# A change to a kernel

A Trainium2 kernel in Tile. Each change is traced through the code before it is run; then its result is given, and at the end why.

## The inputs

From the reference program:

~~~python
D_MODEL = 1024
BATCH = 1
SEQ = 2048
DEPTH = 1
DEC_BATCH = 1
DEC_SEQ = 64
PAST_LEN = 512
CHUNK = 64
D_PLE = 256
D_A = 1024
CONV_W = 3
H_B = 8
K_B = 128
V_B = 128
D_B = H_B * V_B
SPLIT_SIZES = (D_A, D_A, D_A, D_A, H_B * K_B, H_B * K_B, D_B, D_B, D_MODEL, D_MODEL)
N_IN = 4 * D_A + 2 * H_B * K_B + 2 * D_B + 2 * D_MODEL
EPS = 1e-6
QK_SCALE = K_B ** -0.5
kernel_name = 'hybrid_shortconv_hgrn2_stream_step'
_drawn_inputs = setup_inputs
def setup_inputs(seed: int = 0) -> dict:
    key = jax.random.key(seed)
    ks = jax.random.split(key, 20)
    nrm = jax.random.normal
    f32 = jnp.float32
    return {
        'x_prompt': nrm(ks[0], (BATCH, SEQ, D_MODEL), f32),
        'x_sample': nrm(ks[1], (DEC_BATCH, DEC_SEQ, D_MODEL), f32),
        'state_conv': nrm(ks[2], (DEPTH, DEC_BATCH, CONV_W - 1, D_A), f32),
        'state_hgrn': 0.5 * nrm(ks[3], (DEPTH, DEC_BATCH, H_B, K_B, V_B), f32),
        'p_prompt': nrm(ks[4], (DEPTH, BATCH, SEQ, D_PLE), f32),
        'p_sample': nrm(ks[5], (DEPTH, DEC_BATCH, DEC_SEQ, D_PLE), f32),
        'w_in': nrm(ks[6], (DEPTH, D_MODEL, N_IN), f32) * D_MODEL ** -0.5,
        'conv_w': nrm(ks[7], (DEPTH, CONV_W, D_A), f32) * CONV_W ** -0.5,
        'lb_raw': 0.1 * nrm(ks[8], (DEPTH + 1, H_B * K_B), f32),
        'g_pre': 1.0 + 0.05 * nrm(ks[9], (DEPTH, D_MODEL), f32),
        'g_onorm': 1.0 + 0.05 * nrm(ks[10], (DEPTH, D_B), f32),
        'w_a_out': nrm(ks[11], (DEPTH, D_A, D_MODEL), f32) * D_A ** -0.5,
        'w_b_out': nrm(ks[12], (DEPTH, D_B, D_MODEL), f32) * D_B ** -0.5,
        'w_o': nrm(ks[13], (DEPTH, D_MODEL, D_MODEL), f32) * D_MODEL ** -0.5,
        'g_post': 1.0 + 0.05 * nrm(ks[14], (DEPTH, D_MODEL), f32),
        'g_ple': 1.0 + 0.05 * nrm(ks[15], (DEPTH, D_MODEL), f32),
        'w_ple_gate': nrm(ks[16], (DEPTH, D_MODEL, D_MODEL), f32) * D_MODEL ** -0.5,
        'w_ple_proj': nrm(ks[17], (DEPTH, D_PLE, D_MODEL), f32) * D_PLE ** -0.5,
    }
def setup_inputs(seed=0):
    import zlib
    import numpy as np
    out = dict(_drawn_inputs(seed))
    spreads = {}
    factors = {'g_ple': 8.0}
    for name, (base, spread) in spreads.items():
        noise = np.random.default_rng([zlib.crc32(name.encode()), seed]).standard_normal(out[name].shape)
        drawn = base * np.exp(spread * noise) if base else spread * noise
        out[name] = __import__('jax').numpy.asarray(drawn.astype(out[name].dtype))
    for name, factor in factors.items():
        out[name] = (out[name] * factor).astype(out[name].dtype)
    return out
~~~

## The kernel

This version passes the check below. Lines that stand in the diff are not repeated here, as marked.

~~~python
# ... lines 1 to 4 stand in the diff
from concourse.masks import make_identity
from concourse._compat import with_exitstack
F32 = mybir.dt.float32
F32R = mybir.dt.float32r
I32 = mybir.dt.int32
AF = mybir.ActivationFunctionType
ALU = mybir.AluOpType
PSUM = bass.MemoryType.PSUM
P = 128
D = 1024
KB = D // P
NH = 8
CH = 64
SEQ = 2048
DEC = 64
TOK = SEQ + DEC
PLE = 256
EPS = 1e-6
QK_SCALE = 128 ** -0.5
VA, BA, CA, ZA, QQ, FF, IV, ZB, GA, GB = range(10)
W_A, W_B, W_O, W_G = 80, 88, 96, 104
# ... lines 26 to 53 stand in the diff
def hybrid_step(
    ctx: ExitStack,
    tc: tile.TileContext,
    x_tok: bass.AP,
    x_fm: bass.AP,
    p_fm: bass.AP,
    w_blk: bass.AP,
    w_ple: bass.AP,
    vecs: bass.AP,
    hist0: bass.AP,
    s0: bass.AP,
    y_fm: bass.AP,
    conv_p: bass.AP,
    conv_s: bass.AP,
    hgrn_p: bass.AP,
    hgrn_s: bass.AP,
):
# ... lines 71 to 83 stand in the diff
    uid = [0]
    def nm(s):
# ... lines 86 to 92 stand in the diff
    ident = const.tile([P, P], F32, tag="ident", name="ident")
    make_identity(nc, ident)
    ones = const.tile([P, 1], F32, tag="ones", name="ones")
    V.memset(ones, 1.0)
    mhalf = const.tile([P, 1], F32, tag="mhalf", name="mhalf")
    V.memset(mhalf, -0.5)
    caus = const.tile([P, P], I32, tag="caus", name="caus")
    tri = rt(P)
# ... lines 101 to 107 stand in the diff
    for i in range(2):
        t = const.tile([P, NT, P], F32, tag=f"att{i}", name=f"att{i}")
        V.memset(t, 0.0)
        atts.append(t)
    vec = const.tile([P, 9, KB], F32, tag="vec", name="vec")
    G.dma_start(vec, vecs)
    g_pre, g_on, g_post, g_ple = (vec[:, i, :] for i in range(4))
    cw = [vec[:, 4 + i, :] for i in range(3)]
    lb0, lb1 = vec[:, 7, :], vec[:, 8, :]
    lbt = const.tile([P, 4, KB], F32, tag="lbt", name="lbt")
    lb, omlb, nomlb = lbt[:, 0, :], lbt[:, 1, :], lbt[:, 2, :]
    tmp = lbt[:, 3, :]
    V.tensor_tensor(tmp, lb0, lb1, ALU.max)
    V.tensor_tensor(lb, lb0, tmp, ALU.subtract)
    V.tensor_tensor(omlb, lb1, tmp, ALU.subtract)
    A.activation(lb, lb, AF.Exp)
    A.activation(omlb, omlb, AF.Exp)
    V.tensor_tensor(tmp, lb, omlb, ALU.add)
    V.reciprocal(tmp, tmp)
    V.tensor_tensor(lb, lb, tmp, ALU.mult)
    V.tensor_scalar(omlb, lb, -1.0, 1.0, ALU.mult, ALU.add)
    V.tensor_scalar(nomlb, lb, 1.0, -1.0, ALU.mult, ALU.add)
    hist_p = const.tile([P, KB, 2], F32, tag="histp", name="hist_p")
# ... lines 131 to 137 stand in the diff
        else:
            V.tensor_copy(hi, src)
        (V if lo_eng == "dve" else G).tensor_tensor(lo, src, hi.bitcast(F32), ALU.subtract)
    def big_tile(slot):
        return big.tile([P, 2, KB, TB], F32R, tag=slot, name=nm(slot))
    def load_w(idx):
        parts = []
        for hf in range(2):
            raw = wp.tile([P, 4, P], F32, tag="raw", name=nm("raw"), bufs=3)
            SP.dma_start(raw, w_blk[idx, hf])
            hi = wp.tile([P, 4, P], F32R, tag="hi", name=nm("hi"))
            lo = wp.tile([P, 4, P], F32R, tag="lo", name=nm("lo"))
            with tc.high_priority():
# ... lines 151 to 157 stand in the diff
        hi, lo = w[k // 4]
        whi, wlo = hi[:, k % 4, :], lo[:, k % 4, :]
        T.matmul(ps, whi, act[:, 0, k, c], start=k == 0, stop=False)
        T.matmul(ps, whi, act[:, 1, k, c], start=False, stop=False)
        last[0] = T.matmul(ps, wlo, act[:, 0, k, c], start=False, stop=k == KB - 1).ins
    def gemm_ps(s):
        return psg.tile([P, 512], F32, tag="pg", name=nm("pg"))[:, : s["n"]]
    def cols_of(s):
        return slice(s["off"], s["off"] + s["n"])
    def gemm(idx, act, segs):
        w = load_w(idx)
        outs = []
        for s in segs:
            ps = gemm_ps(s)
# ... lines 172 to 177 stand in the diff
        pss = [gemm_ps(s) for _ in idxs]
        for ps, w in zip(pss, ws):
            for k in range(KB - 1):
                mm3(ps, w, act, k, cols_of(s))
        with placed():
            for ps, w in zip(pss, ws):
                mm3(ps, w, act, KB - 1, cols_of(s))
        return pss
    def tiles_of(n):
        return [(i, i * P, min(P, n - i * P)) for i in range((n + P - 1) // P)]
    def rstd_of(ms_ap, out_ap, scale):
        V.tensor_scalar(out_ap, ms_ap, scale, EPS, ALU.mult, ALU.add)
        shape = [out_ap.shape[0], out_ap.shape[1]]
        G.tensor_tensor(out_ap, out_ap, mhalf[: shape[0], :].to_broadcast(shape), ALU.pow)
    def spread(cols, n):
        pb = ps_attn()
        with placed():
            for i, o, ln in tiles_of(n):
# ... lines 196 to 204 stand in the diff
        with placed():
            for i, o, ln in tiles_of(n):
                T.matmul(pc[:ln, i : i + 1], acc[:, o : o + ln], ones, start=True, stop=True)
        nf = n // P
        if nf:
            rstd_of(pc[:, :nf], cols[:, :nf], 1.0 / D)
# ... lines 211 to 216 stand in the diff
            cols = small.tile([P, NT], F32, tag="cols", name=nm("cols"))
# ... lines 218 to 224 stand in the diff
                rstd_of(sc[:ln, 0:1], cols[:ln, i : i + 1], 1.0 / D)
            s["cols"] = cols
        yield
        for s in segs:
            n = s["n"]
# ... lines 230 to 503 stand in the diff
            evac(1, pss[1:])
            j0 = 2
# ... lines 506 to 526 stand in the diff
        rs = spread(cols, n)
        for j in range(KB):
# ... lines 529 to 566 stand in the diff
            yield
    def run(gen, n=None):
        got = None
        for i, got in enumerate(gen):
            if n is not None and i + 1 == n:
                break
# ... lines 573 to 635 stand in the diff
    import numpy as np
    import concourse.bacc as bacc
    from concourse.bass_utils import run_bass_kernel_spmd
    i = {k: np.asarray(v) for k, v in inputs.items()}
# ... lines 640 to 647 stand in the diff
    vecs = np.stack(rows).reshape(9, KB, P).transpose(2, 0, 1)
    arrays = dict(
        x_tok=x,
        x_fm=x.T,
        p_fm=p.T,
        w_blk=w,
        w_ple=blocked(i["w_ple_proj"][0]),
        vecs=vecs,
        hist0=i["state_conv"][0, 0].reshape(2, KB, P).transpose(2, 1, 0),
        s0=i["state_hgrn"][0, 0],
    )
    arrays = {k: np.ascontiguousarray(v) for k, v in arrays.items()}
    outs = dict(y_fm=(D, TOK), conv_p=(P, KB, 2), conv_s=(P, KB, 2), hgrn_p=(NH, P, P), hgrn_s=(NH, P, P))
    nc = bacc.Bacc("TRN2", target_bir_lowering=False, num_devices=1)
    args = {k: nc.dram_tensor(k, a.shape, mybir.dt.from_np(a.dtype), kind="ExternalInput").ap() for k, a in arrays.items()}
    args |= {k: nc.dram_tensor(k, s, F32, kind="ExternalOutput").ap() for k, s in outs.items()}
    with tile.TileContext(nc) as tc:
        hybrid_step(tc, **args)
    r = run_bass_kernel_spmd(nc, [arrays], core_ids=[0]).results[0]
# ... lines 667 to 670 stand in the diff
~~~

## The check

Each version is built for the chip and then run in the instruction-level simulator with its race detector on. The run must end, and the outputs must be finite and agree with the reference within bounds. A version can fail by a data race, a semaphore race, a deadlock, NaN or inf, wrong values, a read of memory that it has not written, or a refusal by the build. The simulator fills memory that was never written with NaN and refuses most reads of bytes that still belong to an earlier tile. Tile gives a tile its slot at its first write; tiles of one tag take their slots in the order in which the code first writes them, while other ready work may be reordered; a deadlock over slots is found when the kernel is built.

## Change 1, to the kernel above

~~~diff
--- before.py
+++ after.py
@@ -1,4 +1,5 @@
 from contextlib import ExitStack, nullcontext
+from functools import partial
 import concourse.bass as bass
 import concourse.tile as tile
 from concourse import mybir
@@ -26,28 +27,29 @@
 LEAD = (1, 1, 5, 1)
 REST = 3
 PRE = 5
-TAIL = (1, 1, 3, 1)
-BLOCKS = [[512], [512], [512], [320, 256]]
+RING = 13
+XB = 3
+TAIL = (1, 1, 4, 1)
+TAIL2 = (1, 1, 3, 1)
+CUT = 512
+BLOCKS = [[288, 288], [512], [512], [512]]
 def plan():
     out, t0 = [], 0
     for sizes in BLOCKS:
-        segs, off = [], 0
-        for n in sizes:
-            g, runs, o = [], [], 0
-            n_p = max(0, min(n, SEQ - t0))
-            while o < n_p:
-                ln = min(2 * CH, n_p - o)
-                g.append(dict(off=o, len=ln, sample=False, first=t0 + o == 0))
-                o += ln
-            if n_p:
-                runs.append((0, n_p, False))
-            if n > n_p:
-                g.append(dict(off=n_p, len=n - n_p, sample=True, first=False))
-                runs.append((n_p, n - n_p, True))
-            segs.append(dict(t0=t0, off=off, n=n, groups=g, runs=runs, last=t0 <= SEQ - 1 < t0 + n))
-            t0 += n
-            off += n
-        out.append(segs)
+        n = sum(sizes)
+        segs = [dict(t0=t0 + sum(sizes[:i]), off=sum(sizes[:i]), n=w) for i, w in enumerate(sizes)]
+        runs, groups = [], []
+        for lo, hi, sample in ((0, CUT, False), (CUT, CUT + DEC, True), (CUT + DEC, TOK, False)):
+            a, b = max(lo, t0) - t0, min(hi, t0 + n) - t0
+            if a < b:
+                runs.append((a, b - a, sample))
+                for o in range(a, b, 2 * CH):
+                    groups.append(dict(off=o, len=min(2 * CH, b - o), sample=sample, first=t0 + o == 0))
+        npair = sum(g["len"] == 2 * CH for g in groups)
+        assert all(g["len"] == 2 * CH for g in groups[:npair])
+        parts = [groups[i : i + 4] for i in range(0, npair, 4)] + [[g] for g in groups[npair:]]
+        out.append(dict(t0=t0, n=n, segs=segs, runs=runs, npair=npair, parts=parts, groups=groups, last=t0 + n == TOK))
+        t0 += n
     assert t0 == TOK
     return out
 @with_exitstack
@@ -71,13 +73,12 @@
     nc = tc.nc
     V, A, G, T, SP = nc.vector, nc.scalar, nc.gpsimd, nc.tensor, nc.sync
     blocks = plan()
-    TB = max(sum(s["n"] for s in b) for b in blocks)
-    NS = max(s["n"] for b in blocks for s in b)
-    NT = (NS + P - 1) // P
+    TB = max(b["n"] for b in blocks)
+    NT = 4
     const = ctx.enter_context(tc.tile_pool(name="const", bufs=1))
     big = ctx.enter_context(tc.tile_pool(name="big", bufs=1))
     wp = ctx.enter_context(tc.tile_pool(name="wp", bufs=4))
-    ring = ctx.enter_context(tc.tile_pool(name="ring", bufs=18))
+    ring = ctx.enter_context(tc.tile_pool(name="ring", bufs=RING))
     small = ctx.enter_context(tc.tile_pool(name="small", bufs=4))
     psg = ctx.enter_context(tc.tile_pool(name="psg", bufs=5, space=PSUM))
     psa = ctx.enter_context(tc.tile_pool(name="psa", bufs=3, space=PSUM))
@@ -86,7 +87,7 @@
         uid[0] += 1
         return f"{s}_{uid[0]}"
     def rt(n=None):
-        t = ring.tile([P, NS + 4], F32, tag="r", name=nm("r"))
+        t = ring.tile([P, TB + 4], F32, tag="r", name=nm("r"))
         return t if n is None else t[:, :n]
     def ps_attn():
         return psa.tile([P, 512], F32, tag="pa", name=nm("pa"))
@@ -101,7 +102,7 @@
     G.memset(tri, 1.0)
     G.affine_select(out=tri, in_=tri, pattern=[[1, P]], compare_op=ALU.is_ge, fill=0.0, base=0, channel_multiplier=-1)
     V.tensor_copy(caus, tri)
-    keep = const.tile([P, NS], F32, tag="keep", name="keep")
+    keep = const.tile([P, TB], F32, tag="keep", name="keep")
     V.memset(keep, 1.0)
     V.memset(keep.rearrange("p (c t) -> p c t", t=CH)[:, :, 0:1], 0.0)
     atts = []
@@ -131,7 +132,7 @@
     V.memset(hist_p, 0.0)
     hist_s = const.tile([P, KB, 2], F32, tag="hists", name="hist_s")
     G.dma_start(hist_s, hist0)
-    state = const.tile([P, NH, P], F32, tag="state", name="state")
+    states = [None] * NH
     def split(src, hi, lo, hi_eng="act", lo_eng="dve"):
         if hi_eng == "act":
             A.copy(hi, src)
@@ -151,7 +152,7 @@
                 split(raw, hi, lo)
             parts.append((hi, lo))
         return parts
-    last = [None]
+    last, hooks = [None], []
     def placed():
         return tc.issue_after(last[0]) if last[0] is not None else nullcontext()
     def mm3(ps, w, act, k, c):
@@ -172,6 +173,8 @@
             for k in range(KB):
                 mm3(ps, w, act, k, cols_of(s))
             outs.append(ps)
+            if hooks:
+                hooks.pop(0)()
         return outs
     def gemm_late(idxs, act, s):
         ws = [load_w(i) for i in idxs]
@@ -196,9 +199,7 @@
                 T.matmul(
                     pb[:, o : o + ln], cols[:ln, i : i + 1].to_broadcast([ln, P]), ident[:ln, :ln], start=True, stop=True
                 )
-        r = rt(n)
-        A.copy(r, pb[:, :n])
-        return r
+        return pb[:, :n]
     def col_rstd(acc, n):
         pc = ps_attn()
         cols = small.tile([P, NT], F32, tag="cols", name=nm("cols"))
@@ -211,6 +212,10 @@
         if n % P:
             rstd_of(pc[: n % P, nf : nf + 1], cols[: n % P, nf : nf + 1], 1.0 / D)
         return cols
+    def load_x(s, k):
+        t = ring.tile([P, 512], F32, tag="x", name=nm("x"), bufs=XB)[:, : s["n"]]
+        SP.dma_start(t, x_fm[k * P : (k + 1) * P, s["t0"] : s["t0"] + s["n"]])
+        return t
     def prenorm(segs, h):
         for s in segs:
             n = s["n"]
@@ -218,7 +223,7 @@
             for i, o, ln in tiles_of(n):
                 sc = small.tile([P, 2], F32, tag="ss2", name=nm("ss2"))
                 for hf in range(2):
-                    xt = wp.tile([P, 512], F32, tag="raw", name=nm("xt"), bufs=3)
+                    xt = rt(512)
                     SP.dma_start(xt[:ln], x_tok[s["t0"] + o : s["t0"] + o + ln, hf * 512 : hf * 512 + 512])
                     A.activation(xt[:ln], xt[:ln], AF.Square, accum_out=sc[:ln, hf : hf + 1])
                 V.tensor_tensor(sc[:ln, 0:1], sc[:ln, 0:1], sc[:ln, 1:2], ALU.add)
@@ -230,274 +235,229 @@
             rs = spread(s["cols"], n)
             c = slice(s["off"], s["off"] + n)
             for k in range(KB):
-                xk = rt(n)
-                SP.dma_start(xk, x_fm[k * P : (k + 1) * P, s["t0"] : s["t0"] + n])
+                xk = load_x(s, k)
                 V.scalar_tensor_tensor(xk, xk, g_pre[:, k : k + 1], rs, ALU.mult, ALU.mult)
                 split(xk, h[:, 0, k, c], h[:, 1, k, c])
                 yield
-    def path_a(segs, h, a, js):
-        for j in js:
-            p_c = gemm(CA * 8 + j, h, segs)
-            cs = []
-            for s, ps in zip(segs, p_c):
-                t = rt(s["n"])
-                A.copy(t, ps)
-                cs.append(t)
+    def path_a(bl, h, a):
+        segs, n = bl["segs"], bl["n"]
+        for j in range(KB):
+            ct = rt(n)
+            for s, ps in zip(segs, gemm(CA * 8 + j, h, segs)):
+                A.copy(ct[:, cols_of(s)], ps)
             yield
-            p_v = gemm(VA * 8 + j, h, segs)
-            cv = []
-            for s, ps, ct in zip(segs, p_v, cs):
-                u = rt()
-                pos = 0
-                conv = rt(s["n"])
-                for o, ln, smp in s["runs"]:
-                    hist = hist_s if smp else hist_p
-                    G.tensor_copy(u[:, pos : pos + 2], hist[:, j, :])
-                    V.tensor_tensor(u[:, pos + 2 : pos + 2 + ln], ps[:, o : o + ln], ct[:, o : o + ln], ALU.mult)
-                    G.tensor_copy(hist[:, j, :], u[:, pos + ln : pos + ln + 2])
-                    d = conv[:, o : o + ln]
-                    V.tensor_scalar(d, u[:, pos : pos + ln], cw[0][:, j : j + 1], None, ALU.mult)
-                    for w in (1, 2):
-                        V.scalar_tensor_tensor(d, u[:, pos + w : pos + w + ln], cw[w][:, j : j + 1], d, ALU.mult, ALU.add)
-                    pos += ln + 2
-                cv.append(conv)
+            u, conv = rt(), rt(n)
+            pos = [r[0] + 2 * i for i, r in enumerate(bl["runs"])]
+            hists = [hist_s if r[2] else hist_p for r in bl["runs"]]
+            for q, hist in zip(pos, hists):
+                G.tensor_copy(u[:, q : q + 2], hist[:, j, :])
+            for s, ps in zip(segs, gemm(VA * 8 + j, h, segs)):
+                for (o, ln, _), q in zip(bl["runs"], pos):
+                    lo, hi = max(o, s["off"]), min(o + ln, s["off"] + s["n"])
+                    if lo < hi:
+                        V.tensor_tensor(
+                            u[:, q + 2 + lo - o : q + 2 + hi - o], ps[:, lo - s["off"] : hi - s["off"]], ct[:, lo:hi], ALU.mult
+                        )
+            for (o, ln, _), q, hist in zip(bl["runs"], pos, hists):
+                d = conv[:, o : o + ln]
+                A.mul(d, u[:, q : q + ln], cw[0][:, j : j + 1])
+                for w in (1, 2):
+                    V.scalar_tensor_tensor(d, u[:, q + w : q + w + ln], cw[w][:, j : j + 1], d, ALU.mult, ALU.add)
+                G.tensor_copy(hist[:, j, :], u[:, q + ln : q + ln + 2])
             yield
-            p_z = gemm(ZA * 8 + j, h, segs)
-            zs = []
-            for s, ps in zip(segs, p_z):
-                t = rt(s["n"])
-                A.activation(t, ps, AF.Sigmoid)
-                V.tensor_tensor(t, ps, t, ALU.mult)
-                zs.append(t)
+            z = rt(n)
+            for s, ps in zip(segs, gemm(ZA * 8 + j, h, segs)):
+                A.activation(z[:, cols_of(s)], ps, AF.Sigmoid)
+                V.tensor_tensor(z[:, cols_of(s)], ps, z[:, cols_of(s)], ALU.mult)
             yield
-            p_b = gemm(BA * 8 + j, h, segs)
-            for s, ps, z, conv in zip(segs, p_b, zs, cv):
-                c = slice(s["off"], s["off"] + s["n"])
-                V.tensor_tensor(z, ps, z, ALU.mult)
-                V.tensor_tensor(conv, z, conv, ALU.mult)
-                split(conv, a[:, 0, j, c], a[:, 1, j, c])
+            for s, ps in zip(segs, gemm(BA * 8 + j, h, segs)):
+                V.tensor_tensor(z[:, cols_of(s)], ps, z[:, cols_of(s)], ALU.mult)
+            V.tensor_tensor(conv, z, conv, ALU.mult)
+            split(conv, a[:, 0, j, :n], a[:, 1, j, :n])
             yield
-    def gates(segs, h, idx):
-        sg = []
-        for s, ps in zip(segs, gemm(idx, h, segs)):
-            t = rt(s["n"])
+    def gates(bl, h, idx):
+        t = rt(bl["n"])
+        for s, ps in zip(bl["segs"], gemm(idx, h, bl["segs"])):
+            A.activation(t[:, cols_of(s)], ps, AF.Sigmoid)
+        return t
+    def chunks(t):
+        return t.rearrange("p (c t) -> p c t", t=CH)
+    def head_prep(bl, h, hd):
+        segs, n, npair = bl["segs"], bl["n"], bl["npair"]
+        nch, np1, np3 = n // CH, npair * P, npair * 3 * CH
+        sf, lg, b, eq = rt(n), rt(n), rt(n), rt(n)
+        for s, ps in zip(segs, gemm(FF * 8 + hd, h, segs)):
+            A.activation(sf[:, cols_of(s)], ps, AF.Sigmoid)
+        A.activation(lg, sf, AF.Ln, bias=lb[:, hd : hd + 1], scale=omlb[:, hd : hd + 1])
+        V.tensor_scalar(sf, sf, nomlb[:, hd : hd + 1], omlb[:, hd : hd + 1], ALU.mult, ALU.add)
+        V.tensor_tensor_scan(b, keep[:, :n], lg, 0.0, ALU.mult, ALU.add)
+        ref = chunks(b)[:, :, CH // 2 - 1 : CH // 2]
+        V.tensor_tensor(chunks(lg), chunks(b), ref.to_broadcast([P, nch, CH]), ALU.subtract)
+        qc = small.tile([P, 2, TB // CH], F32, tag="qc", name=nm("qc"))
+        f, r = qc[:, 0, :nch], qc[:, 1, :nch]
+        A.activation(r, ref.rearrange("p c o -> p (c o)"), AF.Exp)
+        A.activation(eq, lg, AF.Exp)
+        A.activation(lg, lg, AF.Exp, scale=-1.0)
+        V.tensor_tensor(f[:, 1:nch], r[:, 1:nch], chunks(eq)[:, : nch - 1, CH - 1], ALU.mult)
+        V.tensor_copy(f[:, 0:1], r[:, 0:1])
+        for g in bl["groups"]:
+            if g["sample"]:
+                c = g["off"] // CH
+                V.tensor_copy(f[:, c : c + 1], r[:, c : c + 1])
+        ke = ring.tile([P, TB // P * 3 * CH + CH], F32, tag="ke", name=nm("ke"), bufs=2)
+        ke4 = ke[:, :np3].rearrange("p (g c t) -> p g c t", c=3, t=CH)
+        f1, f2 = f[:, 0 : 2 * npair : 2], f[:, 1 : 2 * npair : 2]
+        def pairs(t):
+            return t[:, :np1].rearrange("p (g c t) -> p g c t", c=2, t=CH)
+        V.tensor_tensor(ke4[:, :, 0:3:2, :], pairs(sf), pairs(lg), ALU.mult)
+        V.tensor_tensor(ke4[:, :, 1, :], ke4[:, :, 0, :], f2.unsqueeze(2).to_broadcast([P, npair, CH]), ALU.mult)
+        V.tensor_tensor(f2, f2, f1, ALU.mult)
+        if n > np1:
+            V.tensor_tensor(ke[:, np3 : np3 + n - np1], sf[:, np1:n], lg[:, np1:n], ALU.mult)
+        yield
+        qe, qx = rt(n), rt(n)
+        for s, ps in zip(segs, gemm(QQ * 8 + hd, h, segs)):
+            t = qe[:, cols_of(s)]
             A.activation(t, ps, AF.Sigmoid)
-            sg.append(t)
-        return sg
-    def head_prep(segs, h, hd):
-        p_f = gemm(FF * 8 + hd, h, segs)
-        st = []
-        for s, ps in zip(segs, p_f):
-            n, nch = s["n"], s["n"] // CH
-            d = dict()
-            sf = rt(n)
-            A.activation(sf, ps, AF.Sigmoid)
-            lg = rt(n)
-            A.activation(lg, sf, AF.Ln, bias=lb[:, hd : hd + 1], scale=omlb[:, hd : hd + 1])
-            V.tensor_scalar(sf, sf, nomlb[:, hd : hd + 1], omlb[:, hd : hd + 1], ALU.mult, ALU.add)
-            b = rt(n)
-            V.tensor_tensor_scan(b, keep[:, :n], lg, 0.0, ALU.mult, ALU.add)
-            b3 = b.rearrange("p (c t) -> p c t", t=CH)
-            ref = b3[:, :, CH // 2 - 1 : CH // 2]
-            lg3 = lg.rearrange("p (c t) -> p c t", t=CH)
-            V.tensor_tensor(lg3, b3, ref.to_broadcast([P, nch, CH]), ALU.subtract)
-            qc = small.tile([P, 2, NS // CH], F32, tag="qc", name=nm("qc"))
-            r = qc[:, 1, :nch]
-            A.activation(r, ref.rearrange("p c o -> p (c o)"), AF.Exp)
-            eq = rt(n)
-            A.activation(eq, lg, AF.Exp)
-            A.activation(lg, lg, AF.Exp, scale=-1.0)
-            eq3 = eq.rearrange("p (c t) -> p c t", t=CH)
-            f = qc[:, 0, :nch]
-            if nch > 1:
-                V.tensor_tensor(f[:, 1:nch], r[:, 1:nch], eq3[:, : nch - 1, CH - 1], ALU.mult)
-            V.tensor_copy(f[:, 0:1], r[:, 0:1])
-            for g in s["groups"]:
-                if g["sample"] and g["off"]:
-                    c = g["off"] // CH
-                    V.tensor_copy(f[:, c : c + 1], r[:, c : c + 1])
-            npair = sum(g["len"] == P for g in s["groups"])
-            np3 = npair * 3 * CH
-            ke = ring.tile([P, NS // P * 3 * CH], F32, tag="ke", name=nm("ke"), bufs=2)
-            pr = slice(0, npair * P)
-            pair4 = lambda t: t[:, pr].rearrange("p (g c t) -> p g c t", c=2, t=CH)
-            ke4 = ke[:, :np3].rearrange("p (g c t) -> p g c t", c=3, t=CH)
-            if npair:
-                V.tensor_tensor(ke4[:, :, 0:3:2, :], pair4(sf), pair4(lg), ALU.mult)
-                f2 = f[:, 1 : 2 * npair : 2].unsqueeze(2)
-                V.tensor_tensor(ke4[:, :, 1, :], ke4[:, :, 0, :], f2.to_broadcast([P, npair, CH]), ALU.mult)
-                V.tensor_tensor(f[:, 1 : 2 * npair : 2], f[:, 1 : 2 * npair : 2], f[:, 0 : 2 * npair : 2], ALU.mult)
-            if n > npair * P:
-                V.tensor_tensor(ke[:, np3 : np3 + n - npair * P], sf[:, npair * P : n], lg[:, npair * P : n], ALU.mult)
-            d.update(eq=eq, eq3=eq3, f=f, ke=ke, np3=np3, npair=npair)
-            st.append(d)
-        yield st
-        p_q = gemm(QQ * 8 + hd, h, segs)
-        for s, ps, d in zip(segs, p_q, st):
-            n, nch = s["n"], s["n"] // CH
-            sq = rt(n)
-            A.activation(sq, ps, AF.Sigmoid)
-            V.scalar_tensor_tensor(sq, ps, QK_SCALE, sq, ALU.mult, ALU.mult)
-            V.tensor_tensor(sq, sq, d["eq"], ALU.mult)
-            qx = rt(n)
-            V.tensor_tensor(
-                qx.rearrange("p (c t) -> p c t", t=CH),
-                sq.rearrange("p (c t) -> p c t", t=CH),
-                d["f"].unsqueeze(2).to_broadcast([P, nch, CH]),
-                ALU.mult,
-            )
-            d.update(qe=sq, qx=qx)
-        yield
-        p_v = gemm(IV * 8 + hd, h, segs)
-        for s, ps, d in zip(segs, p_v, st):
-            vt = rt(s["n"])
-            A.copy(vt, ps)
-            d["vt"] = vt
-        yield
-        p_z = gemm(ZB * 8 + hd, h, segs)
-        zs = []
-        for s, ps in zip(segs, p_z):
-            t = rt(s["n"])
+            V.scalar_tensor_tensor(t, ps, QK_SCALE, t, ALU.mult, ALU.mult)
+        V.tensor_tensor(qe, qe, eq, ALU.mult)
+        V.tensor_tensor(chunks(qx), chunks(qe), f.unsqueeze(2).to_broadcast([P, nch, CH]), ALU.mult)
+        yield
+        vt = rt(n)
+        for s, ps in zip(segs, gemm(IV * 8 + hd, h, segs)):
+            A.copy(vt[:, cols_of(s)], ps)
+        yield
+        z = rt(n)
+        for s, ps in zip(segs, gemm(ZB * 8 + hd, h, segs)):
+            t = z[:, cols_of(s)]
             A.activation(t, ps, AF.Sigmoid)
             V.tensor_tensor(t, ps, t, ALU.mult)
-            zs.append(t)
-        yield zs
+        yield dict(eq=eq, f=f, ke=ke, np1=np1, np3=np3, qe=qe, qx=qx, vt=vt, z=z, last=bl["last"])
     cnt = [0]
     def cols3(t, nt):
         return t[:, : nt * P].rearrange("p (g c) -> p g c", c=P)
-    def head_attn(segs, hd, st):
-        outs = []
-        for s, d in zip(segs, st):
-            gs = s["groups"]
-            nt = len(gs)
-            npair = d["npair"]
-            ke, np3, qe, qx = d["ke"], d["np3"], d["qe"], d["qx"]
-            def ke_cols(i, g, part):
-                if g["len"] == P:
-                    b0 = i * 3 * CH
-                    return ke[:, b0 : b0 + CH] if part == 0 else ke[:, b0 + CH : b0 + 3 * CH]
-                b0 = np3 + g["off"] - npair * P
+    def head_attn(gs, d, hd, ob):
+        nt, ln = len(gs), gs[0]["len"]
+        o0, n = gs[0]["off"], nt * ln
+        ke, qe, z = d["ke"], d["qe"], d["z"]
+        def tile3():
+            if nt == 1:
+                return small.tile([P, 1, P], F32, tag="one", name=nm("one"))
+            return cols3(rt(), nt)
+        def ke_cols(g, both):
+            if ln == CH:
+                b0 = d["np3"] + g["off"] - d["np1"]
                 return ke[:, b0 : b0 + CH]
-            spans = []
-            if npair:
-                spans.append((slice(0, npair), P))
-            for i in range(npair, nt):
-                spans.append((slice(i, i + 1), CH))
-            p_k, p_v = ps_attn(), ps_attn()
+            b0 = g["off"] // P * 3 * CH
+            return ke[:, b0 + CH : b0 + 3 * CH] if both else ke[:, b0 : b0 + CH]
+        p_k, p_v = ps_attn(), ps_attn()
+        with placed():
             for i, g in enumerate(gs):
-                T.transpose(p_k[: g["len"], i * P : i * P + P], ke_cols(i, g, 1), ident)
-                T.transpose(p_v[: g["len"], i * P : i * P + P], d["vt"][:, g["off"] : g["off"] + g["len"]], ident)
-            kt, vt = cols3(rt(), nt), cols3(rt(), nt)
-            for sl, ln in spans:
-                A.copy(kt[:ln, sl, :], cols3(p_k, nt)[:ln, sl, :])
-                V.tensor_copy(vt[:ln, sl, :], cols3(p_v, nt)[:ln, sl, :])
-            p_a = ps_attn()
-            att = atts[cnt[0] % 2]
-            cnt[0] += 1
+                T.transpose(p_k[:ln, i * P : i * P + P], ke_cols(g, True), ident)
+            for i, g in enumerate(gs):
+                T.transpose(p_v[:ln, i * P : i * P + P], d["vt"][:, g["off"] : g["off"] + ln], ident)
+        kt, v = tile3(), tile3()
+        A.copy(kt[:ln], cols3(p_k, nt)[:ln])
+        A.copy(v[:ln], cols3(p_v, nt)[:ln])
+        p_a = ps_attn()
+        att = atts[cnt[0] % len(atts)]
+        cnt[0] += 1
+        with placed():
             for i, g in enumerate(gs):
                 o = g["off"]
-                T.matmul(p_a[:CH, i * P : i * P + CH], ke_cols(i, g, 0), qe[:, o : o + CH], start=True, stop=True)
-                if g["len"] == P:
-                    T.matmul(p_a[:, i * P + CH : i * P + P], ke_cols(i, g, 1), qe[:, o + CH : o + P], start=True, stop=True)
-            pa3 = cols3(p_a, nt)
-            for sl, ln in spans:
-                k = sl.stop - sl.start
-                V.copy_predicated(att[:CH, sl, :ln], caus[:CH, :ln].unsqueeze(1).to_broadcast([CH, k, ln]), pa3[:CH, sl, :ln])
+                T.matmul(p_a[:CH, i * P : i * P + CH], ke_cols(g, False), qe[:, o : o + CH], start=True, stop=True)
                 if ln == P:
-                    V.copy_predicated(
-                        att[CH:, sl, CH:], caus[CH:, CH:].unsqueeze(1).to_broadcast([CH, k, CH]), pa3[CH:, sl, CH:]
-                    )
-            p_u = ps_attn()
+                    T.matmul(p_a[:, i * P + CH : i * P + P], ke_cols(g, True), qe[:, o + CH : o + P], start=True, stop=True)
+        pa3 = cols3(p_a, nt)
+        V.copy_predicated(att[:CH, :nt, :ln], caus[:CH, :ln].unsqueeze(1).to_broadcast([CH, nt, ln]), pa3[:CH, :, :ln])
+        if ln == P:
+            V.copy_predicated(att[CH:, :nt, CH:], caus[CH:, CH:].unsqueeze(1).to_broadcast([CH, nt, CH]), pa3[CH:, :, CH:])
+        yield
+        p_u = ps_attn()
+        with placed():
+            for i in range(nt):
+                T.matmul(p_u[:, i * P : i * P + P], kt[:ln, i, :], v[:ln, i, :], start=True, stop=True)
+        ss = tile3()
+        prevs = []
+        sample = gs[0]["sample"]
+        if sample:
+            cur = small.tile([P, P], F32, tag="s0", name=nm("s0"), bufs=2)
+            G.dma_start(cur, s0[hd])
+        else:
+            cur = states[hd]
+        for i, g in enumerate(gs):
+            u = p_u[:, i * P : i * P + P]
+            c = (g["off"] + ln) // CH - 1
+            if g["first"]:
+                prevs.append(None)
+                V.tensor_copy(ss[:, i, :], u)
+            else:
+                prevs.append(cur)
+                V.scalar_tensor_tensor(ss[:, i, :], cur, d["f"][:, c : c + 1], u, ALU.mult, ALU.add)
+            cur = ss[:, i, :]
+        end = small.tile([P, P], F32, tag="state", name=nm("state"), bufs=NH + 2)
+        V.tensor_scalar(end, cur, d["eq"][:, c * CH + CH - 1 : c * CH + CH], None, ALU.mult)
+        if sample:
+            G.dma_start(hgrn_s[hd], end)
+        else:
+            states[hd] = end
+            if d["last"]:
+                G.dma_start(hgrn_p[hd], end)
+        yield
+        p_o = ps_attn()
+        with placed():
             for i, g in enumerate(gs):
-                ln = g["len"]
-                T.matmul(p_u[:, i * P : i * P + P], kt[:ln, i, :], vt[:ln, i, :], start=True, stop=True)
-            ss = cols3(rt(), nt)
-            prev = []
-            cur = state[:, hd, :]
-            for i, g in enumerate(gs):
-                u = p_u[:, i * P : i * P + P]
-                if g["sample"]:
-                    cur = small.tile([P, P], F32, tag="s0", name=nm("s0"), bufs=2)
-                    G.dma_start(cur, s0[hd])
-                prev.append(None if g["first"] else cur)
-                c = (g["off"] + g["len"]) // CH - 1
-                if g["first"]:
-                    V.tensor_copy(ss[:, i, :], u)
-                else:
-                    V.scalar_tensor_tensor(ss[:, i, :], cur, d["f"][:, c : c + 1], u, ALU.mult, ALU.add)
-                cur = ss[:, i, :]
-                end = i + 1 == nt or gs[i + 1]["sample"]
-                if g["sample"]:
-                    fin = small.tile([P, P], F32, tag="sf", name=nm("sf"), bufs=2)
-                    V.tensor_scalar(fin, cur, d["eq3"][:, c, CH - 1 : CH], None, ALU.mult)
-                    G.dma_start(hgrn_s[hd], fin)
-                elif end:
-                    d["fin"] = (cur, d["eq3"][:, c, CH - 1 : CH])
-            p_o = ps_attn()
-            for i, g in enumerate(gs):
-                ln, o = g["len"], g["off"]
+                o = g["off"]
                 dst = p_o[:ln, i * P : i * P + P]
-                T.matmul(dst, att[:ln, i, :ln], vt[:ln, i, :], start=True, stop=prev[i] is None)
-                if prev[i] is not None:
-                    T.matmul(dst, qx[:, o : o + ln], prev[i], start=False, stop=True)
-            if "fin" in d:
-                V.tensor_scalar(state[:, hd, :], d["fin"][0], d["fin"][1], None, ALU.mult)
-            if s["last"]:
-                G.dma_start(hgrn_p[hd], state[:, hd, :])
-            on = cols3(rt(), nt)
-            ms = small.tile([P, NT], F32, tag="cols", name=nm("ms"))
-            po3 = cols3(p_o, nt)
-            for sl, ln in spans:
-                k = sl.stop - sl.start
-                A.activation(on[:ln, sl, :], po3[:ln, sl, :], AF.Square)
-                V.tensor_reduce(ms[:ln, sl], on[:ln, sl, :], axis=mybir.AxisListType.X, op=ALU.add)
-                rstd_of(ms[:ln, sl], ms[:ln, sl], 1.0 / P)
-                V.tensor_tensor(on[:ln, sl, :], po3[:ln, sl, :], ms[:ln, sl].unsqueeze(2).to_broadcast([ln, k, P]), ALU.mult)
-            outs.append(on)
-        return outs
-    def head_out(segs, hd, ons, zs, ob):
-        for s, on, z in zip(segs, ons, zs):
-            n = s["n"]
-            p_t = ps_attn()
-            with placed():
-                for i, g in enumerate(s["groups"]):
-                    ln = g["len"]
-                    T.transpose(p_t[:, g["off"] : g["off"] + ln], on[:ln, i, :], ident[:ln, :ln])
-            V.scalar_tensor_tensor(z, p_t[:, :n], g_on[:, hd : hd + 1], z, ALU.mult, ALU.mult)
-            c = slice(s["off"], s["off"] + n)
-            split(z, ob[:, 0, hd, c], ob[:, 1, hd, c])
-    def path_b(segs, h, ob):
-        prev = None
+                T.matmul(dst, att[:ln, i, :ln], v[:ln, i, :], start=True, stop=prevs[i] is None)
+                if prevs[i] is not None:
+                    T.matmul(dst, d["qx"][:, o : o + ln], prevs[i], start=False, stop=True)
+        on = tile3()
+        ms = small.tile([P, NT], F32, tag="cols", name=nm("ms"))
+        po3 = cols3(p_o, nt)
+        A.activation(on[:ln], po3[:ln], AF.Square)
+        V.tensor_reduce(ms[:ln, :nt], on[:ln], axis=mybir.AxisListType.X, op=ALU.add)
+        rstd_of(ms[:ln, :nt], ms[:ln, :nt], 1.0 / P)
+        V.tensor_tensor(on[:ln], po3[:ln], ms[:ln, :nt].unsqueeze(2).to_broadcast([ln, nt, P]), ALU.mult)
+        yield
+        p_t = ps_attn()
+        with placed():
+            for i in range(nt):
+                T.transpose(p_t[:, i * ln : i * ln + ln], on[:ln, i, :], ident[:ln, :ln])
+        c = slice(o0, o0 + n)
+        V.scalar_tensor_tensor(z[:, c], p_t[:, :n], g_on[:, hd : hd + 1], z[:, c], ALU.mult, ALU.mult)
+        split(z[:, c], ob[:, 0, hd, c], ob[:, 1, hd, c])
+        yield
+    def path_b(bl, h, ob):
+        sg, d = [], None
+        def fills():
+            for j in range(4):
+                sg.append(gates(bl, h, GB * 8 + j))
+                yield
         for hd in range(NH + 1):
-            steps = head_prep(segs, h, hd) if hd < NH else iter(())
-            st = next(steps, None)
-            if hd == NH:
-                sg = [gates(segs, h, GB * 8)]
-            if prev:
-                ons = head_attn(segs, hd - 1, prev[0])
-            if hd == NH:
-                sg.append(gates(segs, h, GB * 8 + 1))
-            next(steps, None)
-            next(steps, None)
-            if prev:
-                head_out(segs, hd - 1, ons, prev[1], ob)
-            zs = next(steps, None)
-            prev = (st, zs)
-        sg.append(gates(segs, h, GB * 8 + 2))
+            if d:
+                attn = [head_attn(gs, d, hd - 1, ob) for gs in bl["parts"]]
+                hooks.extend(partial(next, g) for _ in range(4) for g in attn)
+            for d in head_prep(bl, h, hd) if hd < NH else fills():
+                pass
+            assert not hooks
         return sg
-    def sum_squares(j, src, acc, n):
+    def sum_squares(j, src, acc, n, eng):
         if j == 0:
             A.activation(acc, src, AF.Square)
         else:
             sq = rt(n)
             A.activation(sq, src, AF.Square)
-            V.tensor_tensor(acc, acc, sq, ALU.add)
-    def final_out(segs, mg, xo):
-        accs = [rt(s["n"]) for s in segs]
+            eng.tensor_tensor(acc, acc, sq, ALU.add)
+    def final_out(segs, mg, xo, acc, end):
         def evac(j, pss):
-            for s, ps, acc in zip(segs, pss, accs):
-                V.tensor_copy(xo[:, j, cols_of(s)], ps)
-                sum_squares(j, ps, acc, s["n"])
+            for s, ps in zip(segs, pss):
+                c = cols_of(s)
+                if end:
+                    A.copy(xo[:, j, c], ps)
+                else:
+                    V.tensor_copy(xo[:, j, c], ps)
+                sum_squares(j, ps, acc[:, c], s["n"], V)
         if len(segs) == 1:
             pss = gemm_late([W_O, W_O + 1], mg, segs[0])
             evac(0, pss[:1])
@@ -506,21 +466,23 @@
         else:
             j0 = 0
         for j in range(j0, KB):
-            yield accs
+            yield
             evac(j, gemm(W_O + j, mg, segs))
-        yield accs
-    def final_norm(s, xo, acc, h2):
+        yield
+    def final_norm(s, xo, acc, acc2, h2, eng):
         n, c = s["n"], cols_of(s)
+        acc, acc2 = acc[:, c], acc2[:, c]
         cols = col_rstd(acc, n)
+        xs = [load_x(s, j) for j in range(XB)]
         yield
         rs = spread(cols, n)
-        acc2 = rt(n)
         for j in range(KB):
-            xk = rt(n)
-            SP.dma_start(xk, x_fm[j * P : (j + 1) * P, s["t0"] : s["t0"] + n])
+            if j + XB < KB:
+                xs.append(load_x(s, j + XB))
+            xk = xs[j]
             V.scalar_tensor_tensor(xo[:, j, c], xo[:, j, c], g_post[:, j : j + 1], rs, ALU.mult, ALU.mult)
             V.tensor_tensor(xo[:, j, c], xo[:, j, c], xk, ALU.add)
-            sum_squares(j, xo[:, j, c], acc2, n)
+            sum_squares(j, xo[:, j, c], acc2, n, eng)
         yield
         cols = col_rstd(acc2, n)
         yield
@@ -529,38 +491,38 @@
             t = rt(n)
             V.scalar_tensor_tensor(t, xo[:, j, c], g_ple[:, j : j + 1], rs, ALU.mult, ALU.mult)
             split(t, h2[:, 0, j, c], h2[:, 1, j, c])
-    def load_p(segs):
+    def load_p(bl):
+        n = bl["n"]
         ph = []
+        for k in range(2):
+            raw = rt(n)
+            SP.dma_start(raw, p_fm[k * P : (k + 1) * P, bl["t0"] : bl["t0"] + n])
+            hi = ring.tile([P, TB + 4], F32R, tag="r", name=nm("phi"))[:, :n]
+            lo = ring.tile([P, TB + 4], F32R, tag="r", name=nm("plo"))[:, :n]
+            split(raw, hi, lo)
+            ph.append((hi, lo))
+        return ph
+    def ple(j, segs, ph):
+        raw = wp.tile([P, 4, P], F32, tag="raw", name=nm("raw"), bufs=3)[:, :2, :]
+        SP.dma_start(raw, w_ple[j])
+        whi = wp.tile([P, 4, P], F32R, tag="hi", name=nm("hi"))[:, :2, :]
+        wlo = wp.tile([P, 4, P], F32R, tag="lo", name=nm("lo"))[:, :2, :]
+        with tc.high_priority():
+            split(raw, whi, wlo)
         for s in segs:
-            n = s["n"]
-            row = []
-            for k in range(2):
-                raw = rt(n)
-                SP.dma_start(raw, p_fm[k * P : (k + 1) * P, s["t0"] : s["t0"] + n])
-                hi = ring.tile([P, NS + 4], F32R, tag="r", name=nm("phi"))[:, :n]
-                lo = ring.tile([P, NS + 4], F32R, tag="r", name=nm("plo"))[:, :n]
-                split(raw, hi, lo)
-                row.append((hi, lo))
-            ph.append(row)
-        return ph
-    def final_gate(segs, xo, h2, ph):
+            pp, c = gemm_ps(s), cols_of(s)
+            for k, (hi, lo) in enumerate(ph):
+                T.matmul(pp, whi[:, k, :], hi[:, c], start=k == 0, stop=False)
+                T.matmul(pp, whi[:, k, :], lo[:, c], start=False, stop=False)
+                last[0] = T.matmul(pp, wlo[:, k, :], hi[:, c], start=False, stop=k == 1).ins
+            yield pp
+    def final_gate(segs, xo, h2, pps):
         for j in range(KB):
             p_g = gemm(W_G + j, h2, segs)
-            raw = wp.tile([P, 4, P], F32, tag="raw", name=nm("raw"), bufs=3)[:, :2, :]
-            SP.dma_start(raw, w_ple[j])
-            whi = wp.tile([P, 4, P], F32R, tag="hi", name=nm("hi"))[:, :2, :]
-            wlo = wp.tile([P, 4, P], F32R, tag="lo", name=nm("lo"))[:, :2, :]
-            split(raw, whi, wlo)
-            for s, ps, row in zip(segs, p_g, ph):
-                n = s["n"]
-                c = slice(s["off"], s["off"] + n)
+            for s, ps, pp in zip(segs, p_g, pps(j)):
+                n, c = s["n"], cols_of(s)
                 t = rt(n)
                 A.activation(t, ps, AF.Sigmoid)
-                pp = psg.tile([P, 512], F32, tag="pg", name=nm("pg"))[:, :n]
-                for k, (hi, lo) in enumerate(row):
-                    T.matmul(pp, whi[:, k, :], hi, start=k == 0, stop=False)
-                    T.matmul(pp, whi[:, k, :], lo, start=False, stop=False)
-                    T.matmul(pp, wlo[:, k, :], hi, start=False, stop=k == 1)
                 V.tensor_tensor(t, pp, t, ALU.mult)
                 V.tensor_tensor(t, t, xo[:, j, c], ALU.add)
                 SP.dma_start(y_fm[j * P : (j + 1) * P, s["t0"] : s["t0"] + n], t)
@@ -573,63 +535,76 @@
         return got
     slots = ["X", "Y"]
     h = big_tile(slots[0])
-    run(prenorm(blocks[0], h))
+    run(prenorm(blocks[0]["segs"], h))
     a = big_tile("Z")
-    lead = path_a(blocks[0], h, a, range(KB))
-    for bi, segs in enumerate(blocks):
+    lead = path_a(blocks[0], h, a)
+    for bi, bl in enumerate(blocks):
+        segs, n = bl["segs"], bl["n"]
         run(lead)
         m = big.tile([P, KB, TB], F32, tag="M", name=nm("m"))
         for j in range(KB):
-            sg = gates(segs, h, GA * 8 + j)
-            for s, t, ps in zip(segs, sg, gemm(W_A + j, a, segs)):
-                V.tensor_tensor(m[:, j, cols_of(s)], ps, t, ALU.mult)
+            sg = gates(bl, h, GA * 8 + j)
+            for s, ps in zip(segs, gemm(W_A + j, a, segs)):
+                V.tensor_tensor(m[:, j, cols_of(s)], ps, sg[:, cols_of(s)], ALU.mult)
         ob = big_tile(slots[1])
-        sgs = path_b(segs, h, ob)
+        sgs = path_b(bl, h, ob)
         mg = big_tile("Z")
         for j in range(KB):
-            sg = sgs[j] if j < len(sgs) else gates(segs, h, GB * 8 + j)
-            for s, t, ps in zip(segs, sg, gemm(W_B + j, ob, segs)):
-                c = cols_of(s)
-                V.tensor_tensor(t, ps, t, ALU.mult)
-                V.tensor_tensor(t, t, m[:, j, c], ALU.add)
-                split(t, mg[:, 0, j, c], mg[:, 1, j, c])
+            sg = sgs[j] if j < len(sgs) else gates(bl, h, GB * 8 + j)
+            for s, ps in zip(segs, gemm(W_B + j, ob, segs)):
+                V.tensor_tensor(sg[:, cols_of(s)], ps, sg[:, cols_of(s)], ALU.mult)
+            V.tensor_tensor(sg, sg, m[:, j, :n], ALU.add)
+            split(sg, mg[:, 0, j, :n], mg[:, 1, j, :n])
         xo = big.tile([P, KB, TB], F32, tag="M", name=nm("xo"))
         h2 = big_tile(slots[0])
         slots.reverse()
-        if bi + 1 < len(blocks):
+        if not bl["last"]:
             h = big_tile(slots[0])
-            pre = prenorm(blocks[bi + 1], h)
+            pre = prenorm(blocks[bi + 1]["segs"], h)
             run(pre, 1)
-            out = final_out(segs, mg, xo)
-            accs = run(out, 1)
+            acc = rt(n)
+            out = final_out(segs, mg, xo, acc, False)
+            run(out, 1)
             for _ in range(PRE):
-                run(pre, 2)
+                run(pre, 2 * len(segs))
                 run(out, 1)
             run(pre)
             run(out)
             a = big_tile("Z")
-            lead = path_a(blocks[bi + 1], h, a, range(KB))
-            norms = [final_norm(s, xo, acc, h2) for s, acc in zip(segs, accs)]
-            ph = load_p(segs)
-            for n in LEAD:
-                run(lead, n)
+            lead = path_a(blocks[bi + 1], h, a)
+            acc2 = rt(n)
+            norms = [final_norm(s, xo, acc, acc2, h2, V) for s in segs]
+            for q in LEAD:
+                run(lead, q)
                 for g in norms:
                     run(g, 1)
             run(lead, REST)
-            run(final_gate(segs, xo, h2, ph))
+            run(final_gate(segs, xo, h2, partial(ple, segs=segs, ph=load_p(bl))))
         else:
-            s0, s1 = segs
-            acc0 = run(final_out([s0], mg, xo))[0]
-            out1 = final_out([s1], mg, xo)
-            acc1 = run(out1, 1)[0]
-            gate0, gate1 = (final_gate([s], xo, h2, load_p([s])) for s in segs)
-            for fill, s, acc in ((out1, s0, acc0), (gate0, s1, acc1)):
-                g = final_norm(s, xo, acc, h2)
-                for n in TAIL:
-                    run(fill, n)
-                    run(g, 1)
-                run(fill)
-            run(gate1)
+            (s,) = segs
+            acc, acc2 = rt(n), rt(n)
+            run(final_out(segs, mg, xo, acc, True))
+            half = n // 2
+            hs = [dict(t0=s["t0"] + o, off=s["off"] + o, n=half) for o in (0, half)]
+            norms = [final_norm(q, xo, acc, acc2, h2, G) for q in hs]
+            pp = big.tile([P, KB, TB], F32, tag=slots[0], name=nm("pp"))
+            ph = load_p(bl)
+            def ple_all():
+                for j in range(KB):
+                    for ps in ple(j, segs, ph):
+                        A.copy(pp[:, j, : s["n"]], ps)
+                    yield
+            fill = ple_all()
+            for i, n in enumerate(TAIL):
+                run(fill, n)
+                run(norms[0], 1)
+            run(fill)
+            gate = [final_gate([q], xo, h2, lambda j, q=q: [pp[:, j, cols_of(q)]]) for q in hs]
+            for n in TAIL2:
+                run(gate[0], n)
+                run(norms[1], 1)
+            run(gate[0])
+            run(gate[1])
     G.dma_start(conv_p, hist_p)
     G.dma_start(conv_s, hist_s)
 def kernel(**inputs):
@@ -640,8 +615,10 @@
     def blocked(w):
         k, n = w.shape
         return w.reshape(k // P, P, n // P, P).transpose(2, 1, 0, 3)
-    x = np.concatenate([i["x_prompt"][0], i["x_sample"][0]], 0)
-    p = np.concatenate([i["p_prompt"][0, 0], i["p_sample"][0, 0]], 0)
+    def tokens(prompt, sample):
+        return np.concatenate([prompt[:CUT], sample, prompt[CUT:]], 0)
+    x = tokens(i["x_prompt"][0], i["x_sample"][0])
+    p = tokens(i["p_prompt"][0, 0], i["p_sample"][0, 0])
     w = np.concatenate([blocked(i[k][0]) for k in ("w_in", "w_a_out", "w_b_out", "w_o", "w_ple_gate")], 0)
     w = w.reshape(-1, P, 2, 4, P).transpose(0, 2, 1, 3, 4)
     rows = [i[k][0] for k in ("g_pre", "g_onorm", "g_post", "g_ple")] + list(i["conv_w"][0]) + list(i["lb_raw"])
@@ -667,4 +644,5 @@
     y = np.ascontiguousarray(r["y_fm"].T)
     conv = [np.ascontiguousarray(r[k].transpose(2, 1, 0)).reshape(1, 1, 2, D) for k in ("conv_p", "conv_s")]
     st = [r[k].reshape(1, 1, NH, P, P) for k in ("hgrn_p", "hgrn_s")]
-    return y[:SEQ].reshape(1, SEQ, D), y[SEQ:].reshape(1, DEC, D), conv[0], st[0], conv[1], st[1]
+    xp = np.concatenate([y[:CUT], y[CUT + DEC :]], 0).reshape(1, SEQ, D)
+    return xp, y[CUT : CUT + DEC].reshape(1, DEC, D), conv[0], st[0], conv[1], st[1]
~~~

### Trace

1. Hunks in order.
 - Imports: adds `partial`.
 - Plan: blocks become 288+288, 512, 512, 512. The sample tokens sit at 512..575, and each block gets block-wide `runs`, `groups` and `parts`.
 - Pools: tag `r` goes from 18 buffers of 516 words to 13 of 580. `keep` has 576 columns. The const `state` becomes the small tag `state`, 10 buffers. New tags are `x` (3) and `one` (4).
 - `gemm` pops a hook after each segment.
 - `spread` returns a PSUM slice.
 - `prenorm` takes its `xt` from `r`.
 - `path_a`, `head_prep` and `head_attn` are rewritten block-wide, and attention runs through hooks.
 - `final_norm` prefetches x; `load_p`, `ple` and `final_gate` are restructured.
 - Last block: halves of 256, with `pp` in a big slot.
 - Host: tokens are reordered and restored.

2. Plan by hand. Block 0 has t0=0, n=576, runs (0,512,False) and (512,64,True). Its groups are at 0, 128, 256, 384, plus one of length 64 at 512. So npair=4 and parts are [4 groups],[1 group]. Block 1 has t0=576; the third range gives (0,512,False), four pairs and one part. Block 3 starts at 1600 and ends at 2112, so `last` is true. Total 576+1536=2112 satisfies the assert. The host puts `sample` after `prompt[:512]` and `xp` undoes it with the same CUT.

3. Does SBUF still fit? Bytes per partition, rounded to 32:
 - big: 3×36864+18432=129024
 - wp: 6144+8192+8192=22528
 - ring: 13×2336=30368, x 6144, ke 832×4×2=6656
 - small: cols 128, ss2 128, qc 384, one 2048, s0 1024, state 5120, together 8832
 - const: ident 512, ones and mhalf 64, caus 512, keep 2304, atts 4096, vec 288, lbt 128, hists 128, together 8032

 The sum is 211584. The Trainium skill's SBUF page gives 224−16, about 208 KiB. It fits with about 1,200 to spare. PSUM stays at 5+3 banks.

4. Convolution buffer, block 0. `pos` = [0, 514]. Seg 1 spans 288..575. For run 0 it writes u[290:514] from ps[0:224]; for run 1 it writes u[516:580] from ps[224:288]. The history copies fill u[0:2] and u[514:516]. Width is TB+4=580, exactly used. Every tap read, up to u[514+2+64), is written. `hist_p` is saved from u[512:514] and block 1 reads it.

5. Hooks. `hooks.extend(... for _ in range(4) for g in attn)` gives 8 in block 0 and 4 elsewhere. Four gemms times segments pop 8 and 4. At hd=8, `fills` makes four gemms too. `head_attn` has four yields, so `next` never raises StopIteration, and `assert not hooks` holds. `d` is bound when each generator is created, so rebinding it in the for loop does no harm.

6. Ring `r`, live tiles in code order, middle head. Previous head: eq, qe, qx, vt, z (5). Hook step 1 adds kt, v (7). Then sf, lg, b, eq make at most 11 of 13. Before `QQ` completes, sf, lg, b and old vt go. Step 2 adds ss, then qe and qx; step 3 adds `on` after kt is finished. The peak stays at most 11. At hd=8 the four gates fit easily. During the gate phase `ph` holds 4 and path_a about 2. Tag `one` has kt, v, ss and on: at most 4.

7. States. Tag `state` has 10 buffers. At block 1, eight old tiles plus the new `end` make 9, because the old one is read by `qx` matmuls in step 3. Block 0 peaks at 8 prompt states plus a sample one, 9. Sample part: c=(512+64)//64−1=8 and f[:,8] is overwritten with r[:,8], so `s0` is scaled without the prompt's decay. The prompt part's `end` uses column 511 of eq, and block 1 restarts with f[:,0]=r[:,0].

8. ke slices. np3=768, and the sample's columns are 768..831 of an 832-wide tile. Pairs use off//128×192. f1 and f2 are four columns each. Everything read was written.

9. Attention masks. Part A takes atts[0], part B atts[1]. Part B touches only [:64,0,:64]. The lower-left quarter and the non-causal entries keep the memset zeros.

10. `spread` in PSUM: is each consumer legal? Each is `V.scalar_tensor_tensor(..., g, rs, ...)` with an SBUF first tensor, hence one PSUM tensor input, which the skill's PSUM page allows. In `sum_squares`, `G` takes only acc and sq, both SBUF. The held bank occupies one of three `pa` slots during `prenorm`; the interleaved `final_out` uses only `pg`. For n=288 the last tile is 32 wide, and `col_rstd` handles n%P=32 by its second branch.

11. Tag `x`, three slots. In `final_norm`, `xs.append(load_x(s, j + XB))` at j=0 asks for a fourth tile before `xk = xs[0]` is used. The add that frees xs[0] does not depend on that DMA, so it can be scheduled first.

12. Harder case, block 0: both norms run step 1 first, so the order is N0:0-2, N1:0-2, N0:3-7, N1:3-7. N1's tiles take slots as N0's 0-2 are freed. N0's tile 3 then needs N1's j=0 add, which is later in the code. Does N1's j=0 depend on N0's j≥3? It needs `rs` of N1 (its `pa` slot comes after pc0, pc1 and pb0, with three slots and pc0 released), and xo columns 288..575, disjoint from 0..287. Its `placed()` edge names a matmul already issued. The adds for j=1,2 precede their `sq` ring writes, so those ring tiles do not hold the x slots. No cycle exists, provided ready V work may pass blocked work and SBUF dependencies follow regions.

13. Big slots. `h2` takes the dead h slot. In block 3 h is in Y, ob in X, and after `slots.reverse()` `pp` is X: ob's last reads are in the W_B gemms. `n` is rebound by the TAIL loops, but `ple_all` uses `s["n"]`. `norms[0]` gets four runs for three yields plus its end, so h2's first half is written before `gate[0]`; TAIL2 does the same for the second half before `gate[1]`. `run` on an exhausted `pre` simply returns.

14. PSUM groups. p_o closes each group before opening the next in the bank; p_g and pp take separate `pg` tiles, 3 at most. All semaphores are generated.

15. Weighing: no wrong index, unwritten read or illegal operand appeared. The riskiest access is the three-slot `x` prefetch with two interleaved norms, closed by `V.tensor_tensor(xo[:, j, c], xo[:, j, c], xk, ALU.add)` for N1 being independent of N0's later loads. A coarse dependency tracker would turn it into a build deadlock. The SBUF margin is second. The forecast is a pass.

Verdict before the run: it passes the check (chance of passing: 80 in 100).

### Result

The version passed the check.

## Why change 1 passed

A near version deadlocked:

~~~text
DeadlockException: Deadlock detected!
Tile x_1279_8387 (needed by I-8388, InstDMACopy from kernel.py::219) is waiting for a slot of tag 'x' of pool 'ring' (bufs=3); all of that tag's slots are held by x_1265_8330, x_1266_8332, x_1267_8334.
Tile pg_1355_8724 (needed by I-8725, InstMatmult from kernel.py::161) is waiting for a slot of tag 'pg' of pool 'psg' (bufs=5); all of that tag's slots are held by pg_1312_8502, pg_1319_8541, pg_1327_8583, pg_1336_8624, pg_1344_8667.
Tile hi_1387_8873 (needed by I-8875, InstTensorCopy from kernel.py::138) is waiting for a slot of tag 'hi' of pool 'wp' (bufs=4); all of that tag's slots are held by hi_1350_8714, hi_1353_8720, hi_1378_8832, hi_1381_8838.
[cut]
~~~

From that version to this one:

~~~diff
--- before.py
+++ after.py
@@ -200,7 +200,5 @@
                     pb[:, o : o + ln], cols[:ln, i : i + 1].to_broadcast([ln, P]), ident[:ln, :ln], start=True, stop=True
                 )
-        r = rt(n)
-        A.copy(r, pb[:, :n])
-        return r
+        return pb[:, :n]
     def col_rstd(acc, n):
         pc = ps_attn()
~~~

The risk is tag `x` with three buffers and two norms in flight in block 0. Code order of first writes is N0's three prefetches, N1's three, then N0's fourth. That fourth load waits until an N1 add consumes its `xk`, so N1's first adds must not wait for N0's later work.

`return pb[:, :n]` secures this: N1's `rs` takes a `pa` bank and no `r` slot, and at j=0 `sum_squares` writes straight into `acc2`.

In the near version, `r = rt(n)` put `rs` in tag `r`. First writes within a tag follow code order, so N1's `r` came after N0's `sq` tiles for j of 3 and above. Those need x_1279, which waits for x_1265 to x_1267, which wait for N1's `rs`: a cycle.

The names fit. After x_1267, `run(lead, 1)` makes nine (u, conv, six weight tiles, one pg: 1268 to 1276), then `spread` makes pa 1277 and r 1278, then x_1279. That x_1265 to x_1267 are N1's is likely; the message does not name the norm. The `pg` and `hi` waits are likely consequences.

The ordering rule comes from the check's statement, the slot holders from the message.

On a chip. No chip run of this version is shown, and a pass in the simulator leaves that open.

The trace in hindsight. Step 12 decided it: it found the order N0:0-2, N1:0-2, N0:3-7 and closed it because N1's adds need only `rs` from a `pa` slot, disjoint `xo` columns, and no `sq` tile. It did not say that a ring copy of `rs` would close the cycle through tag `r`. Recounted: 211584 bytes with about 1,200 spare, u written up to 580, 8 and 4 hooks, ring peak at most 11, nine state tiles, `pp` in X. The result settles the open proviso of steps 12 and 15, that ready work may pass blocked work and that region dependencies suffice here, and the SBUF margin of step 3.

To carry over. When two generators share a prefetch tag and one holds its slots while the other asks for more, list everything the holder's first consumer needs, including tiles of other tags whose first writes follow the requester's blocked writes in code order.
